# A change to a kernel

A Trainium2 kernel in raw Bass. Each change is traced through the code before it is run; then its result is given, and at the end why.

## The inputs

From the reference program:

~~~python
D_MODEL = 1024
BATCH = 1
SEQ = 256
DEPTH = 2
N_MIXERS = 2
N_ATTN_LAYERS = (DEPTH + 1) // 2
N_MLSTM_LAYERS = DEPTH // 2
DIL_CONFIGS = ((128, 1), (512, 4), (2048, 16))
N_GROUPS = len(DIL_CONFIGS)
ATTN_HEADS = 8
ATTN_HEAD_DIM = 128
ATTN_WIDTH = ATTN_HEADS * ATTN_HEAD_DIM
ATTN_IN_WIDTH = N_GROUPS * 3 * ATTN_WIDTH
ROT_DIM = ATTN_HEAD_DIM // 4
ROPE_THETA = 500000.0
BLOCK = 128
MLSTM_HEADS = 8
MLSTM_QK_DIM = D_MODEL // 2 // MLSTM_HEADS
MLSTM_V_DIM = D_MODEL // MLSTM_HEADS
QK_WIDTH = MLSTM_HEADS * MLSTM_QK_DIM
MLSTM_IN_WIDTH = 2 * QK_WIDTH + 2 * D_MODEL + 2 * MLSTM_HEADS
MLSTM_CHUNK = 64
CONV_WIDTH = 4
D_FF = -(-8 * D_MODEL // (3 * 256)) * 256
RMS_EPS = 1e-6
DEPTH_2 = 4
CTX_LEN = 256
GRID_W = 64
N_MIXERS_2 = 3
N_HEADS = 16
HEAD_DIM = D_MODEL // N_HEADS
ATTN_SCALE = HEAD_DIM ** -0.5
WIN_ROWS_MAX = 8
WIN_COLS = 16
RPB_ROWS = 2 * WIN_ROWS_MAX - 1
RPB_COLS = 2 * WIN_COLS - 1
CONF_KERNEL = 31
SHORT_KERNEL = 3
D_FF_2 = 4 * D_MODEL
def setup_inputs(seed=0):
    out = dict(first_inputs(seed))
    for name, value in second_inputs(seed + 1).items():
        if name != "x":
            out[name + "_2"] = value
    return out
def setup_inputs(seed=0):
    import zlib
    import numpy as np
    out = dict(_drawn_inputs(seed))
    spreads = {}
    factors = {'mlstm_ig_bias': 64.0}
    for name, (base, spread) in spreads.items():
        noise = np.random.default_rng([zlib.crc32(name.encode()), seed]).standard_normal(out[name].shape)
        drawn = base * np.exp(spread * noise) if base else spread * noise
        out[name] = jnp.asarray(drawn.astype(out[name].dtype))
    for name, factor in factors.items():
        out[name] = (out[name] * factor).astype(out[name].dtype)
    return out
~~~

## The kernel

This version passes the check below. Parts that the changes do not touch are left out, as marked.

~~~python
from contextlib import ExitStack
import numpy as np
import concourse.bass as bass
from concourse import mybir
F32 = mybir.dt.float32
F32R = mybir.dt.float32r
I32 = mybir.dt.int32
ALU = mybir.AluOpType
ACT = mybir.ActivationFunctionType
AX = mybir.AxisListType
P = 128
D = 1024
KT = 8
S = 256
# ... lines 15 to 25 left out
ROWS = [("attn_norm", 1), ("mlstm_norm", 1), ("mlstm_head_gain", 1), ("ffn_norm", 2), ("final_norm", 1),
# ... lines 27 to 29 left out
ROW = {}
NROW = 0
for _n, _k in ROWS:
    ROW[_n] = NROW
    NROW += _k
def const_layout():
    at, out = 0, {}
# ... lines 37 to 41 left out
def constants():
    lay, width = const_layout()
    c = np.zeros((P, width), np.float32)
    def put(name, a):
        a = np.asarray(a, np.float32)
        at = lay[name][0]
        c[:a.shape[0], at:at + a.shape[1]] = a
    fold = np.zeros((P, 2))
    for g in range(4):
        fold[32 * g, 0] = fold[32 * g + 1, 1] = 1.0
    put("fold", fold)
    put("ident", np.eye(P))
    put("ones", np.ones((P, P)))
    t = np.arange(S)
    masks = []
    for r, window in ((1, 128), (4, 128), (16, 128)):
        dist = t[:, None] - t[None, :]
        ok = (dist >= 0) & (dist % r == 0) & (dist // r <= window)
        masks.append(np.where(ok, 0.0, NEG))
    put("amask", np.concatenate([m[128:, :] for m in masks] + [m[:128, :128] for m in masks], axis=1))
    col = np.arange(64)
    start = np.clip(col - 8, 0, 48)
    ok = (col[None, :] >= start[:, None]) & (col[None, :] < start[:, None] + 16)
    nm = np.where(ok, 0.0, NEG)
    put("nmask", np.concatenate([nm, nm])[::-1])
    keep = t[:, None] <= t[None, :]
    mm = np.where(keep, 0.0, NEG)
    put("mmask", np.concatenate([mm[:128, :], mm[128:, 128:]], axis=1))
    rot = np.zeros((32, 32))
    for i in range(16):
        rot[16 + i, i] = -1.0
        rot[i, 16 + i] = 1.0
    put("rot", rot)
    put("freq", np.array(ROPE_FREQ + ROPE_FREQ, np.float32)[:, None])
    return c
class Step:
    def matmul(self, *a, **k):
        self.op = lambda e: e.matmul(*a, **k)
    def transpose(self, *a, **k):
        self.op = lambda e: e.transpose(*a, **k)
    def activation(self, *a, **k):
        self.op = lambda e: e.activation(*a, **k)
    def tensor_copy(self, *a, **k):
        self.op = lambda e: e.tensor_copy(*a, **k)
    def tensor_tensor(self, *a, **k):
        self.op = lambda e: e.tensor_tensor(*a, **k)
    def tensor_scalar(self, *a, **k):
        self.op = lambda e: e.tensor_scalar(*a, **k)
    def scalar_tensor_tensor(self, *a, **k):
        self.op = lambda e: e.scalar_tensor_tensor(*a, **k)
# ... lines 92 to 107 left out
class Queue:
    def __init__(self, sem, step=1):
        self.sem, self.n, self.ops, self.seen = sem, 0, [], {}
        self.total = 0
    def wait(self, deps):
        for d in flat(deps):
            sem, v = d
            if self.seen.get(sem.name, 0) < v:
                self.seen[sem.name] = v
                self.ops.append(lambda e, sem=sem, v=v: e.wait_ge(sem, v))
    def go(self, fn, *deps):
        self.wait(deps)
        self.ops.append(step(fn))
        self.total += 1
    def do(self, fn, *deps):
        self.wait(deps)
        self.n += 1
        sem, op = self.sem, step(fn)
        self.total += 1
        self.ops.append(lambda e: op(e).then_inc(sem, 1))
        return (sem, self.n)
    def dma(self, out, in_, sem, *deps):
        self.wait(deps)
        self.ops.append(lambda e: e.dma_start(out, in_).then_inc(sem, 16))
# ... lines 132 to 142 left out
HL = 2
NBANK = 6
def allocate(nc, ctx):
    m = Memory()
    lay, width = const_layout()
    def sb(name, shape, dt=F32, stack=ctx):
        return stack.enter_context(nc.sbuf_tensor(name, shape, dt))
    m.width = lay["amask"][0]
    m.cst = sb("cst", [P, m.width])
    m.PV = sb("PV", [P, KT, NROW])
# ... lines 153 to 157 left out
    m.gb = sb("gb", [8, 2])
    m.stat = sb("stat", [P, 64])
    m.X = sb("X", [P, KT, 512])
    m.raw = [sb(f"raw{i}", [P, 2048]) for i in range(RAW)]
    m.hi = [sb(f"hi{i}", [P, 2048], F32R) for i in range(HL)]
    m.lo = [sb(f"lo{i}", [P, 2048], F32R) for i in range(HL)]
    m.XN = sb("XN", [P, 2, KT, 512], F32R)
    m.SQ = sb("SQ", [P, 2, 512])
    m.SA = sb("SA", [P, 512])
    m.RS = sb("RS", [P, 512])
    m.TN = sb("TN", [P, 2, 512])
# ... lines 169 to 177 stand in the diff
        ("PT1", [P, 2, 3, 384], F32), ("RT", [32, 2, 512], F32))
    m.HF, m.SG = phase(("HF", [P, 2, 22, S], F32R), ("SG", [P, 2, 2, S], F32))
    m.CB, m.QKM, m.VM, m.SO, m.HS, m.WT, m.G8, m.AC, m.HT, m.SG1 = phase(
# ... lines 181 to 201 stand in the diff
def program(m, T, units):
    pe, act, dve, pool = (Queue(m.sem[n]) for n in ("pe", "act", "dve", "pool"))
# ... lines 204 to 210 stand in the diff
    raw_known = set()
    hl_free = [None] * HL
# ... lines 213 to 218 stand in the diff
        assert at < m.width
        return m.cst[0:rows, at:at + w]
    ident, ones = cst("ident"), cst("ones")
    def pv(name, k, i=0):
        r = ROW[name] + i
        return m.PV[:, k, r:r + 1]
    def bank():
        b = state["bank"]
# ... lines 227 to 233 stand in the diff
        raw_count[r] += 16
        sp.dma(m.raw[r][:, 0:n].rearrange("p (k n) -> p k n", k=kt), src, m.sem[f"raw{r}"], raw_free[r])
        landed = (m.sem[f"raw{r}"], raw_count[r])
        if whole:
            ready_at[j] = [landed]
            return
        h = state["halved"] % HL
        state["halved"] += 1
        hl_slot[j] = h
# ... lines 243 to 258 stand in the diff
        n = kt * cols
        if units is not None:
            assert units[j][1:] == (kt, cols, whole)
            if not whole:
                state["last"] = j
            held = sum(not units[i][3] for i in range(state["last"], state["next"]))
            while state["next"] < len(units):
# ... lines 266 to 272 stand in the diff
            return j, m.raw[j % RAW][:, 0:n].rearrange("p (k n) -> p k n", k=kt)
        h = hl_slot.get(j, 0)
        return j, m.hi[h][:, 0:n].rearrange("p (k n) -> p k n", k=kt), \
            m.lo[h][:, 0:n].rearrange("p (k n) -> p k n", k=kt)
    def ready(j, k, kt):
        if units is not None:
            pe.wait([ready_at[j][0 if k < (kt + 1) // 2 else -1]])
    def used(j, tok, whole=False):
        if whole:
            raw_free[j % RAW] = tok
            raw_known.add(j)
        else:
# ... lines 285 to 290 stand in the diff
        todo = list(pend)
        pend.clear()
        for f in todo:
            f()
    def weight(w, k0, kt, c0, cols):
        return w[k0:k0 + kt * P, c0:c0 + cols].rearrange("(k p) n -> p k n", p=P)
    def mm3(out, whi, wlo, xhi, xlo, first, last, signal=False):
        pairs = [(whi, xhi), (whi, xlo), (wlo, xhi)]
        tok = None
        for i, (a, b) in enumerate(pairs):
            f = (lambda e, a=a, b=b, i=i: e.matmul(out, a, b, start=first and i == 0, stop=last and i == 2))
            if (last or signal) and i == 2:
# ... lines 303 to 306 left out
    def beside():
        state["credit"] += state["pace"]
        n, state["pre"] = state["pre"], 0
        if n == 0 and state["credit"] >= 1:
            state["credit"] -= 1
            n = 1
        for _ in range(min(n, state["until"] - mod_next[0])):
            mod_unit()
    def linear(w, k0, kt, c0, cols, xhi, xlo, xtok, evac, adv=1, outer=False):
        j, hi, lo = take(weight(w, k0, kt, c0, cols), kt, cols)
        beside()
        n = xhi(0).shape[-1]
        tiles = list(range(cols // P))
        for group in ([tiles] if outer else [[t] for t in tiles]):
            banks = [bank() for _ in group]
            toks = [None] * len(group)
            for k in range(kt):
                pe.wait([xtok[k]])
# ... lines 325 to 334 left out
    def linear_tok(w, c0, cols, ntt, xtok, evac, adv=1):
        j, hi, lo = take(weight(w, 0, KT, c0, cols), KT, cols)
        beside()
        for t in range(ntt):
            b, acc = bank()
            acc = acc[:, 0:cols]
            for k in range(KT):
                pe.wait([xtok[k]])
# ... lines 343 to 348 left out
            bank_free[b] = evac(t, acc, tok)
            advance(adv)
    def xn(lo, hi):
        return (lambda k: m.XN[:, 0, k, lo:hi]), (lambda k: m.XN[:, 1, k, lo:hi])
    sq_free = [None, None]
    sa_free = [None]
    stat = {"tok": None}
    NP = 6
    def sumsq(src, i, n, tok):
        buf = i % 2
        dst = m.SA[:, 0:n] if i == 0 else m.SQ[:, buf, 0:n]
        a = act.do(lambda e: e.activation(dst, src, ACT.Square), tok, sa_free[0] if i == 0 else sq_free[buf])
        if i == 0:
            stat["sa"] = a
            return
        if i < NP:
            stat["sa"] = pool.do(lambda e: e.tensor_tensor(m.SA[:, 0:n], m.SA[:, 0:n], dst, ALU.add), a, stat["sa"])
            sq_free[buf] = stat["sa"]
            return
        sa = stat["sa"]
        def later():
            if i == NP:
                sa_free[0] = pe.do(lambda e: e.matmul(ps[6][:, 0:n], ones, m.SA[:, 0:n], start=True, stop=False),
                                   sa, bank_free[6])
            stat["tok"] = pe.do(lambda e: e.matmul(ps[6][:, 0:n], ones, dst, start=False, stop=i == KT - 1), a)
            sq_free[buf] = stat["tok"]
# ... lines 375 to 382 stand in the diff
                   stat["tok"], eps_tok, rs_free[0])
        bank_free[6] = t
        return act.do(lambda e: e.activation(out, out, ACT.Exp, scale=-0.5), t)
    rs_free = [None]
    tn_free = [None] * 2
    def halves(dst_hi, dst_lo, src, tok, free=None):
        a = act.do(lambda e: e.activation(dst_hi, src, ACT.Copy), tok, free)
        d = dve.do(lambda e: e.tensor_tensor(dst_lo, src, dst_hi.bitcast(F32), ALU.subtract), a, tok, free)
        return d
    def norm(n, gain, shift=None, fillers=2):
        flush()
        free = (m.sem["pe"], pe.n)
        r = rstd(n, D, m.RS[:, 0:n])
        streams = [(0, n)] if shift is None else [(s * S, (s + 1) * S) for s in range(n // S)]
        split = [None] * KT
        toks = [None] * KT
        for k in range(KT + 1):
            if k < KT:
                buf = k % 2
                hs = []
                for s, (a, b) in enumerate(streams):
                    t = dve.do(lambda e, a=a, b=b, s=s: e.scalar_tensor_tensor(
                        out=m.TN[:, buf, a:b], in0=m.X[:, k, a:b], scalar=gain(k, s), in1=m.RS[:, a:b],
                        op0=ALU.mult, op1=ALU.mult), r, tn_free[buf])
                    hi, tn = m.XN[:, 0, k, a:b], m.TN[:, buf, a:b]
                    if shift is None:
# ... lines 409 to 414 left out
            if k:
# ... lines 416 to 418 left out
                for s, (a, b) in enumerate(streams):
                    hi, lo, tn = m.XN[:, 0, i, a:b], m.XN[:, 1, i, a:b], m.TN[:, buf, a:b]
# ... lines 421 to 429 left out
        state["pre"] += fillers
        return toks
    def residual(j, n, gate, acc, tok, last):
        if gate is None:
            t = dve.do(lambda e: e.tensor_tensor(m.X[:, j, 0:n], acc, m.X[:, j, 0:n], ALU.add), tok)
        else:
            for s in range(n // S):
                t = dve.do(lambda e, s=s: e.scalar_tensor_tensor(
                    out=m.X[:, j, s * S:(s + 1) * S], in0=acc[:, s * S:(s + 1) * S], scalar=gate(j, s),
                    in1=m.X[:, j, s * S:(s + 1) * S], op0=ALU.mult, op1=ALU.add), tok)
        if last:
            sumsq(m.X[:, j, 0:n], j, n, t)
# ... lines 442 to 447 left out
    state["until"] = 48
    state["pace"] = 0.31
    marks = []
    def note(name):
        marks.append((name, pe.total))
    note("setup")
    ld = m.sem["ld"]
    nld = [0]
# ... lines 456 to 469 stand in the diff
    loaded = [(ld, nld[0]), consts]
# ... lines 471 to 490 stand in the diff
    mod_free = [None, None]
    mod_tok = [None] * 4
    gs_tok = [None] * 4
    def mod_unit():
        n = mod_next[0]
# ... lines 496 to 498 left out
        layer, c = n // 24, n % 24
        j, raw = take(weight(T["mod_w_2"][layer], 0, KT, c * 256, 256), KT, 256, True)
        b, acc = bank()
        if units is not None:
            pe.wait(ready_at[j])
        pe.wait([cond[0]])
        for k in range(KT):
            g = 32 * (k % 4)
            f = (lambda e: e.matmul(acc[g:g + 32, 0:256], m.sc[:, k, :], raw[:, k, :], start=k < 4, stop=k >= 4))
            if k < KT - 1:
                pe.go(f)
            else:
                tok = pe.do(f)
        used(j, tok, True)
# ... lines 513 to 518 stand in the diff
                q = pe.do(lambda e: e.matmul(ps[7][:, o:o + 2], m.macc[:, buf, i * P:(i + 1) * P], cst("fold"),
                                             start=True, stop=True),
                          t, consts, bank_free[7] if c == 0 else None)
            mod_free[buf] = q
            if c == 23:
                finish(layer, q)
        pend.append(later)
    def finish(layer, tok):
        r = ROW["mod_b_2"] + 6 * layer
        biased = []
        for i in range(6):
            bias = m.PV[:, :, r + i:r + i + 1].broadcast_to([P, KT, 2])
            biased.append(dve.do(lambda e: e.tensor_tensor(
                m.mod[:, layer, i * KT:(i + 1) * KT, :],
                ps[7][:, i * 16:(i + 1) * 16].rearrange("p (k s) -> p k s", s=2), bias, ALU.add), tok, pv_tok))
        bank_free[7] = biased
        for w, name in ((0, "norm1_g_2"), (1, "norm2_g_2")):
            i = 1 + 3 * w
            r = ROW[name] + layer
            gain = m.PV[:, :, r:r + 1].broadcast_to([P, KT, 2])
            t = dve.do(lambda e, w=w, i=i, gain=gain: e.scalar_tensor_tensor(
                out=m.gs[:, layer, w, :, :], in0=m.mod[:, layer, i * KT:(i + 1) * KT, :], scalar=1.0, in1=gain,
                op0=ALU.add, op1=ALU.mult), biased)
        mod_tok[layer] = t
    def modcol(layer, i):
        return lambda k, s: m.mod[:, layer, i * KT + k, s:s + 1]
    def fill(n):
        for _ in range(n):
            mod_unit()
            flush()
    def drain(n=0):
        while background:
            advance()
            if n:
                mod_unit()
# ... lines 554 to 559 stand in the diff
    sc_tok = act.do(lambda e: e.activation(m.sc[:, :, 0:2], m.PV[:, :, c0:c0 + 2], ACT.Silu), pv_tok, sc_zero)
    cond[0] = sc_tok
    A = m.ang
    arrived = (m.sem["pos"], 16)
    t = dve.do(lambda e: e.tensor_copy(A[:, 0, :], m.pos[:, :]), arrived)
    t = dve.do(lambda e: e.tensor_scalar(A[:, 1, :], A[:, 0, :], cst("freq", 32), None, ALU.mult), t, loaded)
    t = dve.do(lambda e: e.tensor_scalar(A[:, 2, :], A[:, 1, :], float(1.0 / (2.0 * np.pi)), ROUND,
                                         ALU.mult, ALU.add), t)
    t = dve.do(lambda e: e.tensor_scalar(A[:, 2, :], A[:, 2, :], ROUND, None, ALU.subtract), t)
    for part in (TWO_PI_A, TWO_PI_B, TWO_PI_C):
        t = dve.do(lambda e, part=part: e.scalar_tensor_tensor(
            out=A[:, 1, :], in0=A[:, 2, :], scalar=-part, in1=A[:, 1, :], op0=ALU.mult, op1=ALU.add), t)
    t = dve.do(lambda e: e.tensor_scalar(A[:, 1, :], A[:, 1, :], 3.1415925, -3.1415925, ALU.min, ALU.max), t)
    t = dve.do(lambda e: e.scalar_tensor_tensor(out=A[:, 3, :], in0=A[:, 1, :], scalar=-1.0, in1=A[:, 1, :],
                                                op0=ALU.mult, op1=ALU.max), t)
    t = dve.do(lambda e: e.tensor_scalar(A[:, 3, :], A[:, 3, :], -1.0, float(np.pi / 2), ALU.mult, ALU.add), t)
    act.do(lambda e: e.activation(m.rope[:, 0, :], A[:, 3, :], ACT.Sin), t)
    rope_tok = act.do(lambda e: e.activation(m.rope[:, 1, :], A[:, 1, :], ACT.Sin), t)
    tables(LNEXP)
    xhi, xlo = xn(0, S)
    w = T["attn_w_in"][0]
    scale = float(P) ** -0.5
# ... lines 582 to 586 left out
    def attend1(pair, qk_tok, v_tok):
        pbuf = pair % 2
        probs = {}
        def scores(h):
# ... lines 591 to 598 left out
            at = 0
            toks = []
            for n, part in enumerate(parts):
# ... lines 602 to 604 left out
                end = o + width
# ... lines 606 to 623 left out
        def turn(h):
# ... lines 625 to 658 left out
    for pair in range(4):
# ... lines 660 to 662 left out
        for g in range(3):
            for which in range(2):
# ... lines 665 to 672 left out
                def rotate(dst=dst, got=got, qk_tok=qk_tok):
# ... lines 674 to 683 left out
                    bank_free[b] = t1
                    t2 = dve.do(lambda e: e.tensor_tensor(dst[0:32, :, :], dst[0:32, :, :], cos, ALU.mult),
                                tok, got)
                    qk_tok.append(dve.do(lambda e: e.tensor_tensor(dst[0:32, :, :], dst[0:32, :, :], rt,
                                                                   ALU.add), t1, t2))
                pend.append(rotate)
            col = ((g * 3 + 2) * 8 + pair * 2) * P
            def evac(t, acc, tok):
                r = act.do(lambda e: e.activation(m.V1[:, pbuf, t, g, :], acc, ACT.Copy), tok, qk_free[pbuf])
                v_tok.append(r)
                return r
            linear_tok(w, col, 256, 2, xt, evac)
        flush()
        assert not background
        background.append(attend1(pair, qk_tok, v_tok))
    note("attn last")
# ... lines 700 to 703 left out
                return residual(c * 2 + t, n, gate, acc, tok, True)
            linear(wsrc, 0, KT, c * 256, 256, xh, xl, xtok, evac, outer=outer and c == 0)
    note("attn out")
    mh, ml = xn(S, 512)
    grow(mh, ml, otoks, S, None, T["attn_w_out"][0])
    def swiglu(layer):
# ... lines 710 to 716 stand in the diff
        tables(SILU)
        htok = [None] * 22
        note("ffn in")
        sg_free = [None] * 2
        sg_tok = {}
        for j in range(11):
# ... lines 723 to 726 left out
            def evac_u(t, acc, tok):
                buf = j % 2
                r = dve.do(lambda e: e.tensor_tensor(m.SG[:, buf, t, :], acc, m.SG[:, buf, t, :], ALU.mult),
                           tok, sg_tok[t])
                i = 2 * j + t
                htok[i] = halves(m.HF[:, 0, i, :], m.HF[:, 1, i, :], m.SG[:, buf, t, :], r)
                if t == 1:
                    sg_free[buf] = [htok[i - 1], htok[i]]
# ... lines 735 to 742 stand in the diff
            banks = [bank(), bank()]
            for part, (k0, kt) in enumerate(((0, 8), (8, 8), (16, 6))):
                j, hi, lo = take(weight(wo, k0 * P, kt, c * 256, 256), kt, 256)
                beside()
                for t in range(2):
                    acc = banks[t][1][:, 0:S]
                    for k in range(kt):
                        kk = k0 + k
                        pe.wait([htok[kk]])
                        ready(j, k, kt)
                        tok = mm3(acc, hi[:, k, t * P:(t + 1) * P], lo[:, k, t * P:(t + 1) * P],
                                  m.HF[:, 0, kk, :], m.HF[:, 1, kk, :], kk == 0, kk == 21, k == kt - 1)
                    if kk == 21:
                        if t == 0:
# ... lines 757 to 770 stand in the diff
    xhi, xlo = xn(0, S)
    w = T["mlstm_w_in"][0]
    pads = pool.do(lambda e: e.memset(m.CB[:, :, 0:3], 0.0), xt)
    one8 = pool.do(lambda e: e.memset(m.G8[:, 7, :], 1.0), xt)
    vone = pool.do(lambda e: e.memset(m.VM[:, :, :, P:P + 1], 1.0), xt)
    j, hi, lo = take(weight(w, 0, KT, 3072, 16), KT, 16)
    beside()
    gbanks = []
    for i in range(2):
        b, acc = bank()
        for k in range(KT):
            pe.wait([xt[k]])
            ready(j, k, KT)
            tok = mm3(acc[0:8, 0:S], hi[:, k, i * 8:i * 8 + 8], lo[:, k, i * 8:i * 8 + 8], xhi(k), xlo(k),
                      k == 0, k == KT - 1)
        gbanks.append((b, acc, tok))
# ... lines 787 to 789 left out
    z = dve.do(lambda e: e.tensor_scalar(G[:, 0, :], gbanks[1][1][0:8, 0:S], m.gb[:, 1:2], None, ALU.add),
               gbanks[1][2], loaded, xt[KT - 1])
    bank_free[gbanks[1][0]] = z
    az = dve.do(lambda e: e.scalar_tensor_tensor(out=G[:, 1, :], in0=G[:, 0, :], scalar=-1.0,
                                                 in1=G[:, 0, :], op0=ALU.mult, op1=ALU.max), z)
    t = act.do(lambda e: e.activation(G[:, 1, :], G[:, 1, :], ACT.Exp, scale=-1.0), az)
    t = act.do(lambda e: e.activation(G[:, 1, :], G[:, 1, :], ACT.Ln, bias=ones[0:8, 0:1]), t)
# ... lines 797 to 803 left out
    bank_free[gbanks[0][0]] = At
# ... lines 805 to 811 left out
        b, acc = bank()
# ... lines 813 to 820 left out
        bank_free[b] = [t, t2]
# ... lines 822 to 828 left out
    def cells():
# ... lines 830 to 854 left out
        def cell(h):
# ... lines 856 to 870 left out
            sq = [act.do(lambda e: e.activation(m.HT[:, buf, i, :], num[:, i, 0:P], ACT.Square,
                                                scale=st[:, 4 + i:5 + i], accum_out=st[:, 6 + i:7 + i]),
# ... lines 873 to 877 left out
            last = [act.do(lambda e: e.activation(m.HT[:, buf, i, :], num[:, i, 0:P], ACT.Copy,
                                                  scale=st[:, 10 + i:11 + i]), t, sq) for i in range(2)]
# ... lines 880 to 920 left out
            r = dve.do(lambda e: e.tensor_scalar(m.QKM[:, k, :], m.CB[:, k, 0:S], pv("mlstm_conv_w", k, 0),
                                                 pv("mlstm_conv_b", k), ALU.mult, ALU.add), got[t], pads)
# ... lines 923 to 956 left out
    background.append(cells())
# ... lines 958 to 965 left out
    grow(mh, ml, otoks, S, None, T["mlstm_w_out"][0])
    swiglu(1)
    fill(48 - mod_next[0])
    state["until"], state["pace"] = 96, 0.0
    note("between")
    flush()
    r = rstd(S, D, m.RS[:, 0:S])
    for k in range(KT):
# ... lines 974 to 980 stand in the diff
        note("na norm")
        xt = norm(512, lambda k, s: m.gs[:, layer, 0, k, s:s + 1], modcol(layer, 0))
        w = T["na_wqkv_2"][slot]
        start = xt[KT - 1]
        tbs = [m.sem["tb0"], m.sem["tb1"]]
        tb_tok = [None] * 16
        tb_free = [None, None]
        nmask = cst("nmask").unsqueeze(1).broadcast_to([P, 4, 64])
        zero = pool.do(lambda e: e.memset(m.TB[:, :, :, S:512], 0.0), xt)
        def table(i):
            pair, qb = i // 2, i % 2
            buf = i % 2
            rpb = T["na_rpb_2"]
            for hh in range(2):
                h = pair * 2 + hh
                for rr in range(2):
                    base = slot * 7440 + h * 465 + (rr + 6 - 2 * qb) * 31 - 48
                    src = bass.AP(tensor=rpb.tensor, offset=base, ap=[[1, 64], [31, 4], [1, 64]])
                    dst = m.TB[rr * 64:rr * 64 + 64, buf, hh, 0:S].rearrange("p (a c) -> p a c", a=4)
                    pool.dma(dst, src, tbs[buf], start, tb_free[buf])
                    tb_count[buf] += 16
            got = []
            for hh in range(2):
                v = m.TB[:, buf, hh, 0:S].rearrange("p (a c) -> p a c", c=64)
                got.append(pool.do(lambda e: e.tensor_tensor(v, v, nmask, ALU.add),
# ... lines 1006 to 1014 left out
        def attend(group, qt, kt_, vt):
            gb = group % 2
# ... lines 1017 to 1073 left out
            def turn(buf, ready_, blocks, where):
                got = []
                for hh in range(2):
# ... lines 1077 to 1081 left out
                    src = acc[:, :].rearrange("p (k q) -> p k q", q=P)[:, :, ::-1]
# ... lines 1083 to 1135 left out
        for group in range(4):
            gb = group % 2
            qt, kt_, vt = [], [], []
            def evac_q(t, acc, tok):
                r = act.do(lambda e: e.activation(m.QB[:, gb, t, 0:n].rearrange("p (b q) -> p b q", q=P),
                                                  acc.rearrange("p (b q) -> p b q", q=P)[:, :, ::-1], ACT.Copy,
                                                  scale=0.125), tok, in_free[gb])
# ... lines 1143 to 1148 left out
            def evac_v(t, acc, tok):
                r = act.do(lambda e: e.activation(m.VB[:, gb, t, :], acc, ACT.Copy), tok, in_free[gb])
                vt.append(r)
                return r
            xh, xl = xn(0, n)
            linear(w, 0, KT, group * 256, 256, xh, xl, xt, evac_q, adv=2, outer=group == 0)
            xh, xl = xn(0, 512)
            linear(w, 0, KT, 1024 + group * 256, 256, xh, xl, xt, evac_k, adv=2)
            linear_tok(w, 2048 + group * 256, 256, 4, xt, evac_v, adv=2)
            flush()
            drain()
            background.append(attend(group, qt, kt_, vt))
        note("na attn")
        drain(8 if layer == 0 else 0)
        note("na out")
        grow(lambda k: m.OB[:, 0, k, 0:n], lambda k: m.OB[:, 1, k, 0:n], otok, n, modcol(layer, 2),
             T["na_wo_2"][slot])
    tb_count = [0, 0]
    def conformer(layer):
        note("cv norm")
        xt = norm(512, lambda k, s: m.gs[:, layer, 0, k, s:s + 1], modcol(layer, 0))
        xh, xl = xn(0, 512)
        w = T["cv_w1_2"][0]
        note("cv w1")
        tables(SIGMOID)
        pads = [pool.do(lambda e, a=a: e.memset(m.U[:, :, :, a:a + 15], 0.0), xt[KT - 1]) for a in (0, 271)]
# ... lines 1175 to 1197 stand in the diff
                at[t] = act.do(lambda e: e.activation(m.AB[:, c % 2, t, :], acc, ACT.Identity,
                                                      bias=pv("cv_b1_2", 2 * c + t, 0)), tok, ab_free[c % 2])
                return at[t]
            def evac_g(t, acc, tok):
                k = 2 * c + t
                r = act.do(lambda e: e.activation(m.SGM[:, t, :], acc, ACT.Sigmoid,
                                                  bias=pv("cv_b1_2", k, 1)), tok, sg_free[t])
                u = dve.do(lambda e: e.tensor_tensor(
                    m.U[:, k, :, 15:271], m.AB[:, c % 2, t, :].rearrange("p (s t) -> p s t", s=2),
                    m.SGM[:, t, :].rearrange("p (s t) -> p s t", s=2), ALU.mult), r, at[t], pads)
                sg_free[t] = u
                if t == 1:
                    ab_free[c % 2] = u
                ut[k] = u
                return r
            if c == 0:
# ... lines 1214 to 1221 stand in the diff
        while mod_next[0] < 96:
# ... lines 1223 to 1228 stand in the diff
        r = act.do(lambda e: e.activation(m.RS[:, :], ps[6][:, :], ACT.Copy, scale=-1.0 / D), stat["tok"], rs_free[0])
        bank_free[6] = r
        for k in range(KT):
            cv_tok[k] = dve.do(lambda e: e.tensor_tensor(m.CV[:, k, :], m.CV[:, k, :], m.RS[:, :], ALU.add), r, cv_tok[k])
            sumsq(m.CV[:, k, :], k, 512, cv_tok[k])
        flush()
        rs_free[0] = cv_tok[KT - 1]
        r = rstd(512, D, m.RS[:, :])
        free = (m.sem["pe"], pe.n)
        toks = []
        for k in range(KT):
            t = dve.do(lambda e: e.scalar_tensor_tensor(out=m.CV[:, k, :], in0=m.CV[:, k, :], scalar=pv("cv_ln_g_2", k),
                                                        in1=m.RS[:, :], op0=ALU.mult, op1=ALU.mult), r, cv_tok[k])
            t = act.do(lambda e: e.activation(m.CV[:, k, :], m.CV[:, k, :], ACT.Silu, bias=pv("cv_ln_b_2", k)), t)
            toks.append(halves(m.XN[:, 0, k, :], m.XN[:, 1, k, :], m.CV[:, k, :], t, free))
        tables(LNEXP)
        rs_free[0] = toks[-1]
        gate = modcol(layer, 2)
        w2 = T["cv_w2_2"][0]
        note("cv w2")
        for c in range(4):
            def evac(t, acc, tok):
                j = 2 * c + t
                buf = t
                y = act.do(lambda e: e.activation(m.AB[:, 0, buf, :], acc, ACT.Identity, bias=pv("cv_b2_2", j)),
# ... lines 1254 to 1259 left out
    def shortconv(layer):
        note("sc norm")
        xt = norm(512, lambda k, s: m.gs[:, layer, 0, k, s:s + 1], modcol(layer, 0))
# ... lines 1263 to 1265 left out
        pads = [pool.do(lambda e, a=a: e.memset(m.UP[:, :, :, :, a:a + 1], 0.0), xt[KT - 1]) for a in (0, 257)]
# ... lines 1267 to 1294 left out
                r = dve.do(lambda e: e.tensor_scalar(out, m.UP[:, buf, t, :, 0:S], pv("sc_conv_2", k, 0), None,
                                                     ALU.mult), uft[t], pads, co_free[buf])
# ... lines 1297 to 1313 left out
    def mlp(layer, n):
        note("mlp norm")
        xt = norm(n, lambda k, s: m.gs[:, layer, 1, k, s:s + 1], modcol(layer, 3))
# ... lines 1317 to 1324 left out
        def up(q):
            buf = q % 2
            toks = [None] * KT
            for c in range(4):
# ... lines 1329 to 1337 left out
                linear(w1, 0, KT, q * D + c * 256, 256, xh, xl, xt, evac, outer=q + c == 0)
            htok[q] = toks
        def down(q):
            buf = q % 2
            hh, hl = (lambda k: m.H2[:, buf, 0, k, 0:n]), (lambda k: m.H2[:, buf, 1, k, 0:n])
            for c in range(4):
# ... lines 1344 to 1346 left out
                linear(w2, q * D, KT, c * 256, 256, hh, hl, htok[q], evac)
# ... lines 1348 to 1354 left out
    conformer(1)
    mlp(1, 512)
    shortconv(2)
    mlp(2, 512)
    neighbourhood(3, 1, False)
    mlp(3, S)
# ... lines 1361 to 1379 stand in the diff
    with ExitStack() as ctx:
        m = allocate(nc, ctx)
        units, _ = program(m, T, None)
        _, q = program(m, T, units)
        block = ctx.enter_context(nc.Block())
        @block.sync
        def _(e):
            for f in q["sp"].ops:
                f(e)
        @block.tensor
        def _(e):
# ... lines 1391 to 1393 left out
        def _(e):
            for f in q["act"].ops:
                f(e)
        @block.vector
        def _(e):
            for f in q["dve"].ops:
                f(e)
        @block.gpsimd
# ... lines 1402 to 1427 stand in the diff
~~~

## The check

Each version is built for the chip and then run in the instruction-level simulator with its race detector on. The run must end, and the outputs must be finite and agree with the reference within bounds. A version can fail by a data race, a semaphore race, a deadlock, NaN or inf, wrong values, a read of memory that it has not written, or a refusal by the build. The simulator fills memory that was never written with NaN and refuses most reads of bytes that still belong to an earlier tile.

## Change 1, to the kernel above

~~~diff
--- before.py
+++ after.py
@@ -169,9 +169,8 @@
     def phase(*tensors):
         with ExitStack() as st:
             return [sb(n, s, d, st) for n, s, d in tensors]
-    m.amask, m.rope, m.rows, m.xin, m.pos, m.ang = phase(
-        ("amask", [P, 1152], F32), ("rope", [32, 2, S], F32), ("rows", [P, D], F32), ("xin", [P, 2, D], F32),
-        ("pos", [32, S], I32), ("ang", [32, 4, S], F32))
+    m.amask, m.rope, m.pos, m.ang = phase(
+        ("amask", [P, 1152], F32), ("rope", [32, 2, S], F32), ("pos", [32, S], I32), ("ang", [32, 4, S], F32))
     _, _, m.QK, m.V1, m.PB, m.PT1, m.RT = phase(
         ("amask_", [P, 1152], F32), ("rope_", [32, 2, S], F32),
         ("QK", [P, 2, 3, 2, 2, S], F32), ("V1", [P, 2, 2, 3, 256], F32), ("PB", [P, 2, 1152], F32),
@@ -181,21 +180,19 @@
         ("CB", [P, KT, 260], F32), ("QKM", [P, KT, S], F32), ("VM", [P, 2, 8, P + 1], F32), ("SO", [P, KT, S], F32),
         ("HS", [P, 2, S], F32), ("WT", [P, 2, 384], F32), ("G8", [8, 8, S], F32),
         ("AC", [P, 2, 2, 8], F32), ("HT", [P, 2, 2, P], F32), ("SG1", [P, 2, S], F32))
-    _, _, m.cin = phase(("HF_", [P, 2, 22, S], F32), ("SG_", [P, 2, 2, S], F32), ("cin", [P, 2, D], F32))
     m.QB, m.KB, m.VB, m.OB, m.TB, m.PB2, m.PT2 = phase(
         ("QB", [P, 2, 2, 512], F32), ("KB", [P, 2, 2, 512], F32), ("VB", [P, 2, 4, 256], F32),
         ("OB", [P, 2, KT, 512], F32R), ("TB", [P, 2, 2, 512], F32), ("PB2", [P, 2, 2, 512], F32),
         ("PT2", [P, 2, 4, S], F32))
     m.H2, m.RL = phase(("H2", [P, 2, 2, KT, 512], F32R), ("RL", [P, 4, 512], F32))
-    m.U, m.CV, m.AB, m.SGM = phase(
+    m.U, m.CV, m.AB, m.SGM, m.TAP = phase(
         ("U", [P, KT, 2, 286], F32), ("CV", [P, KT, 512], F32), ("AB", [P, 2, 2, 512], F32),
-        ("SGM", [P, 2, 512], F32))
+        ("SGM", [P, 2, 512], F32), ("TAP", [P, 4, 512], F32))
     m.YH, m.CG, m.UP, m.CO = phase(
         ("YH", [P, 2, KT, 512], F32R), ("CG", [P, 2, 2, 512], F32), ("UP", [P, 2, 2, 2, 258], F32), ("CO", [P, 2, 2, 512], F32))
-    m.FO, = phase(("FO", [P, 2, D], F32),)
     m.ps = [ctx.enter_context(nc.psum_tensor(f"ps{i}", [P, 512], F32)) for i in range(8)]
     m.sem = {n: ctx.enter_context(nc.semaphore(f"s_{n}"))
-             for n in ["pe", "act", "dve", "pool", "ld", "x", "ci", "pos", "cst", "tb0", "tb1", "out"]
+             for n in ["pe", "act", "dve", "pool", "ld", "x", "pv", "ci", "pos", "cst", "tb0", "tb1", "out"]
              + [f"raw{i}" for i in range(RAW)]}
     m.lay = lay
     return m
@@ -204,7 +201,7 @@
     sp = Queue(None)
     ps = m.ps
     bank_free = [None] * 8
-    state = {"bank": 0, "unit": 0, "next": 0, "halved": 0, "last": 0, "pre": 0, "pace": 0.0, "credit": 0.0}
+    state = {"bank": 0, "unit": 0, "next": 0, "halved": 0, "last": 0, "pre": 0, "turn": 0, "totals": 0, "pace": 0.0, "credit": 0.0}
     order = []
     raw_free = [None] * RAW
     raw_count = [0] * RAW
@@ -213,6 +210,7 @@
     hl_slot = {}
     ready_at = {}
     background = []
+    apart = []
     pend = []
     def cst(name, rows=P):
         at, w = m.lay[name]
@@ -227,7 +225,7 @@
         state["bank"] = (b + 1) % NBANK
         pe.wait([bank_free[b]])
         return b, ps[b]
-    def bring(j):
+    def bring(j, late):
         src, kt, cols, whole = units[j]
         r = j % RAW
         n = kt * cols
@@ -243,16 +241,23 @@
         raw, hi, lo = m.raw[r], m.hi[h], m.lo[h]
         cuts = [0, (kt + 1) // 2 * cols, n]
         ready_at[j] = []
-        free = []
-        for a, b in zip(cuts, cuts[1:]):
-            t = act.do(lambda e: e.activation(hi[:, a:b], raw[:, a:b], ACT.Copy), landed, hl_free[h])
-            d = dve.do(lambda e: e.tensor_tensor(lo[:, a:b], raw[:, a:b], hi[:, a:b].bitcast(F32), ALU.subtract),
-                       landed, t, hl_free[h])
-            ready_at[j].append(d)
-            free += [t, d]
-        raw_free[r] = free
-        raw_known.add(j)
+        def split():
+            free = []
+            for a, b in zip(cuts, cuts[1:]):
+                t = act.do(lambda e: e.activation(hi[:, a:b], raw[:, a:b], ACT.Copy), landed, hl_free[h])
+                d = dve.do(lambda e: e.tensor_tensor(lo[:, a:b], raw[:, a:b], hi[:, a:b].bitcast(F32), ALU.subtract),
+                           landed, t, hl_free[h])
+                ready_at[j].append(d)
+                free += [t, d]
+            raw_free[r] = free
+            raw_known.add(j)
+        late.append(split)
+    late = []
+    def splits():
+        while late:
+            late.pop(0)()
     def take(src, kt, cols, whole=False):
+        splits()
         j = state["unit"]
         state["unit"] += 1
         order.append((src, kt, cols, whole))
@@ -266,7 +271,9 @@
                 i = state["next"]
                 if i > j and (held + (not units[i][3]) > HL or (i >= RAW and i - RAW not in raw_known)):
                     break
-                bring(i)
+                bring(i, late)
+                if not whole:
+                    splits()
                 held += not units[i][3]
                 state["next"] += 1
         if whole:
@@ -285,6 +292,9 @@
             hl_free[hl_slot.get(j, 0)] = tok
     def advance(n=1):
         for _ in range(n):
+            state["turn"] += 1
+            if apart and state["turn"] % 2 == 0 and next(apart[0], None) is None:
+                apart.pop(0)
             if background and next(background[0], None) is None:
                 background.pop(0)
     def flush():
@@ -375,8 +385,10 @@
         pend.append(later)
     def total(src, i, n, tok):
         def later():
-            stat["tok"] = pe.do(lambda e: e.matmul(ps[6][:, 0:n], ones, src, start=i == 0, stop=i == KT - 1),
-                                tok, bank_free[6] if i == 0 else None)
+            at = state["totals"]
+            state["totals"] += 1
+            stat["tok"] = pe.do(lambda e: e.matmul(ps[6][:, 0:n], ones, src, start=at == 0, stop=at == KT - 1),
+                                tok, bank_free[6] if at == 0 else None)
         pend.append(later)
     def rstd(n, count, out):
         t = act.do(lambda e: e.activation(out, ps[6][:, 0:n], ACT.Ln, bias=m.eps[:, 0:1], scale=1.0 / count),
@@ -456,14 +468,10 @@
     def load(out, in_, q=act):
         q.dma(out, in_, ld)
         nld[0] += 16
-    sp.dma(m.xin[:, :, :], T["x"][0].rearrange("(t p) d -> p t d", p=P), m.sem["x"])
+    sp.dma(m.X[:, :, 0:S], T["x"], m.sem["x"])
     sp.dma(m.cst[:, :], T["consts"][:, 0:m.width], m.sem["cst"])
-    for name, k in ROWS:
-        src = T[name]
-        r = ROW[name]
-        load(m.rows[r:r + k, :], src)
-    load(m.gb[:, 0:1], T["mlstm_ig_bias"].rearrange("a h -> h a"))
-    load(m.gb[:, 1:2], T["mlstm_fg_bias"].rearrange("a h -> h a"))
+    sp.dma(m.PV[:, :, :], T["params"], m.sem["pv"])
+    load(m.gb[:, :], T["gate_bias"])
     load(m.amask[:, :], T["consts"][:, m.width:m.width + 1152])
     sp.dma(m.pos[:, :], T["positions"].broadcast_to([32, S]), m.sem["pos"])
     consts = (m.sem["cst"], 16)
@@ -471,20 +479,8 @@
     x_in, c_in = (m.sem["x"], 16), (m.sem["ci"], 16)
     eps_tok = dve.do(lambda e: e.memset(m.eps[:, :], 1e-6))
     for j in range(KT):
-        b, acc = bank()
-        for t in range(2):
-            tok = pe.do(lambda e: e.transpose(acc[:, t * P:(t + 1) * P], m.xin[:, t, j * P:(j + 1) * P], ident),
-                        x_in, consts)
-        t = dve.do(lambda e: e.tensor_copy(m.X[:, j, 0:S], acc[:, 0:S]), tok)
-        bank_free[b] = t
-        sumsq(m.X[:, j, 0:S], j, S, t)
-    pv_tok = None
-    for k in range(KT):
-        b, acc = bank()
-        t = pe.do(lambda e: e.transpose(acc[:, 0:NROW], m.rows[0:NROW, k * P:(k + 1) * P], ident[0:NROW, 0:NROW]),
-                  loaded)
-        pv_tok = dve.do(lambda e: e.tensor_copy(m.PV[:, k, :], acc[:, 0:NROW]), t)
-        bank_free[b] = pv_tok
+        sumsq(m.X[:, j, 0:S], j, S, x_in)
+    pv_tok = (m.sem["pv"], 16)
     c0 = ROW["c_2"]
     sc_zero = dve.do(lambda e: e.memset(m.sc[:, :, :], 0.0))
     flush()
@@ -513,6 +509,7 @@
         buf = n % 2
         t = act.do(lambda e: e.activation(m.macc[:, buf, :], acc[:, 0:256], ACT.Copy), tok, mod_free[buf])
         bank_free[b] = t
+        splits()
         def later():
             for i in range(2):
                 o = (2 * c + i) * 2
@@ -554,6 +551,7 @@
                 n -= 1
             flush()
     note("attn norm")
+    dve.wait([pv_tok, x_in])
     tables(LNEXP)
     xt = norm(S, lambda k, s: pv("attn_norm", k))
     tables(SILU)
@@ -710,7 +708,7 @@
         note("ffn")
         xt = norm(S, lambda k, s: pv("ffn_norm", k, layer))
         if layer == 1:
-            pool.dma(m.cin[:, :, :], T["ctx_2"][0].rearrange("(t p) d -> p t d", p=P), m.sem["ci"], xt)
+            pool.dma(m.X[:, :, S:512], T["ctx_2"], m.sem["ci"], xt)
         xhi, xlo = xn(0, S)
         w = T["ffn_w_in"][layer]
         wo = T["ffn_w_out"][layer]
@@ -735,8 +733,6 @@
                 return r
             linear(w, 0, KT, j * 256, 256, xhi, xlo, xt, evac_g, outer=j == 0)
             linear(w, 0, KT, DFF + j * 256, 256, xhi, xlo, xt, evac_u)
-            if layer == 1 and j == 4:
-                background.append(enter_ctx())
         tables(LNEXP)
         note("ffn out")
         for c in range(4):
@@ -757,14 +753,6 @@
                             flush()
                         bank_free[banks[t][0]] = residual(c * 2 + t, S, None, acc, tok, True)
                 used(j, tok)
-    def enter_ctx():
-        for j in range(KT):
-            b, acc = bank()
-            for t in range(2):
-                tok = pe.do(lambda e: e.transpose(acc[:, t * P:(t + 1) * P], m.cin[:, t, j * P:(j + 1) * P], ident),
-                            c_in, consts)
-            bank_free[b] = dve.do(lambda e: e.tensor_copy(m.X[:, j, S:512], acc[:, 0:S]), tok)
-            yield True
     swiglu(0)
     note("mlstm")
     xt = norm(S, lambda k, s: pv("mlstm_norm", k))
@@ -974,7 +962,7 @@
         t = dve.do(lambda e: e.scalar_tensor_tensor(out=m.X[:, k, 0:S], in0=m.X[:, k, 0:S],
                                                     scalar=pv("final_norm", k), in1=m.RS[:, 0:S],
                                                     op0=ALU.mult, op1=ALU.mult), r)
-        sumsq(m.X[:, k, :], k, 512, t)
+        sumsq(m.X[:, k, :], k, 512, [t, c_in])
     rs_free[0] = t
     def neighbourhood(layer, slot, ctx_out):
         n = 512 if ctx_out else S
@@ -1175,23 +1163,43 @@
         ab_free = [None, None]
         cv_tok = [None] * KT
         ut = {}
-        def convolve(engines, tiles):
+        def shifted(k):
+            return m.CV[:, k, :].rearrange("p (s t) -> p s t", s=2)
+        def convolve(tiles):
             r = {}
-            out = {k: m.CV[:, k, :].rearrange("p (s t) -> p s t", s=2) for k in tiles}
             for i in range(31):
-                for q, k in zip(engines, tiles):
+                for k in tiles:
+                    out = shifted(k)
                     if i == 0:
-                        r[k] = q.do(lambda e: e.tensor_scalar(out[k], m.U[:, k, :, 0:S], pv("cv_dw_2", k, 0),
-                                                              pv("cv_dwb_2", k), ALU.mult, ALU.add), ut[k], pads)
+                        r[k] = dve.do(lambda e: e.tensor_scalar(out, m.U[:, k, :, 0:S], pv("cv_dw_2", k, 0),
+                                                                pv("cv_dwb_2", k), ALU.mult, ALU.add), ut[k], pads)
                     else:
-                        r[k] = q.do(lambda e: e.scalar_tensor_tensor(
-                            out=out[k], in0=m.U[:, k, :, i:i + S], scalar=pv("cv_dw_2", k, i), in1=out[k],
+                        r[k] = dve.do(lambda e: e.scalar_tensor_tensor(
+                            out=out, in0=m.U[:, k, :, i:i + S], scalar=pv("cv_dw_2", k, i), in1=out,
                             op0=ALU.mult, op1=ALU.add), r[k])
                     if i == 30:
                         cv_tok[k] = r[k]
                         total(m.CV[:, k, :], k, 512, r[k])
-                    if q is dve:
-                        yield True
+                    yield True
+        def convolve_apart(tiles):
+            for k in tiles:
+                while k not in ut:
+                    yield True
+                out = shifted(k)
+                sums = act.do(lambda e: e.activation(out, m.U[:, k, :, 0:S], ACT.Identity, scale=pv("cv_dw_2", k, 0),
+                                                     bias=pv("cv_dwb_2", k)), ut[k], pads)
+                for i in range(1, 31):
+                    buf = i % 4
+                    tap = m.TAP[:, buf, :].rearrange("p (s t) -> p s t", s=2)
+                    t = act.do(lambda e: e.activation(tap, m.U[:, k, :, i:i + S], ACT.Copy, scale=pv("cv_dw_2", k, i)),
+                               tap_free[buf])
+                    sums = tap_free[buf] = pool.do(lambda e: e.tensor_tensor(out, out, tap, ALU.add), t, sums)
+                    if i == 30:
+                        cv_tok[k] = sums
+                        total(m.CV[:, k, :], k, 512, sums)
+                    yield True
+        tap_free = [None] * 4
+        apart.append(convolve_apart((1, 3)))
         for c in range(4):
             at = {}
             def evac_a(t, acc, tok):
@@ -1214,8 +1222,8 @@
                 sg_free = [None, None]
             linear(w, 0, KT, c * 256, 256, xh, xl, xt, evac_a, adv=5, outer=c == 0)
             linear(w, 0, KT, 1024 + c * 256, 256, xh, xl, xt, evac_g, adv=5)
-            background.append(convolve((dve, dve), (2 * c, 2 * c + 1)))
-            for _ in range(12):
+            background.append(convolve((2 * c,) if c < 2 else (2 * c, 2 * c + 1)))
+            for _ in range((4, 6, 8, 10)[c]):
                 mod_unit()
                 advance(3)
                 flush()
@@ -1223,6 +1231,8 @@
             mod_unit()
             advance(3)
             flush()
+        while apart:
+            advance()
         drain()
         tables(LNEXP)
         note("cv ln")
@@ -1361,19 +1371,14 @@
     note("final")
     flush()
     r = rstd(S, D, m.RS[:, 0:S])
-    fo = []
     for k in range(KT):
-        buf = k % 2
         t = dve.do(lambda e: e.scalar_tensor_tensor(out=m.X[:, k, 0:S], in0=m.X[:, k, 0:S], scalar=pv("final_g_2", k),
                                                     in1=m.RS[:, 0:S], op0=ALU.mult, op1=ALU.mult), r)
-        b, acc = bank()
-        for i in range(2):
-            tok = pe.do(lambda e, i=i: e.transpose(acc[:, i * P:(i + 1) * P], m.X[:, k, i * P:(i + 1) * P], ident), t)
-        t = act.do(lambda e: e.activation(m.FO[:, :, k * P:(k + 1) * P],
-                                          acc[:, 0:S].rearrange("p (i d) -> p i d", i=2), ACT.Copy), tok)
-        bank_free[b] = t
-    sp.dma(T["out"][0].rearrange("(t p) d -> p t d", p=P), m.FO[:, :, :], m.sem["out"], t)
-    sp.wait([(m.sem["out"], 16)])
+        half, end = divmod(k, KT // 2)
+        if end == KT // 2 - 1:
+            at = half * KT // 2
+            sp.dma(T["out"][:, at:k + 1, :], m.X[:, at:k + 1, 0:S], m.sem["out"], t)
+    sp.wait([(m.sem["out"], 32)])
     note("end")
     return order, {"marks": marks, "pe": pe, "act": act, "dve": dve, "pool": pool, "sp": sp}
 def build(nc, T):
@@ -1402,26 +1407,26 @@
         def _(e):
             for f in q["pool"].ops:
                 f(e)
-_INS = ["x", "positions", "attn_norm", "attn_w_in", "attn_w_out", "mlstm_norm", "mlstm_w_in", "mlstm_conv_w",
-        "mlstm_conv_b", "mlstm_ig_bias", "mlstm_fg_bias", "mlstm_head_gain", "mlstm_w_out", "ffn_norm", "ffn_w_in",
-        "ffn_w_out", "final_norm", "c_2", "ctx_2", "c_ctx_2", "mod_w_2", "mod_b_2", "norm1_g_2", "norm2_g_2",
-        "mlp_w1_2", "mlp_w2_2", "na_wqkv_2", "na_wo_2", "na_rpb_2", "cv_w1_2", "cv_b1_2", "cv_dw_2", "cv_dwb_2",
-        "cv_ln_g_2", "cv_ln_b_2", "cv_w2_2", "cv_b2_2", "sc_win_2", "sc_conv_2", "sc_wout_2", "final_g_2"]
-_AS_ROWS = {name: k for name, k in ROWS}
+_INS = ["positions", "attn_w_in", "attn_w_out", "mlstm_w_in", "mlstm_w_out", "ffn_w_in", "ffn_w_out", "mod_w_2",
+        "mlp_w1_2", "mlp_w2_2", "na_wqkv_2", "na_wo_2", "na_rpb_2", "cv_w1_2", "cv_w2_2", "sc_win_2", "sc_wout_2"]
+def feature_major(a):
+    return np.ascontiguousarray(np.asarray(a).reshape(-1, KT, P).transpose(2, 1, 0))
+def lay_out(inputs):
+    arrays = {name: np.ascontiguousarray(inputs[name]) for name in _INS}
+    arrays["x"] = feature_major(inputs["x"])
+    arrays["ctx_2"] = feature_major(inputs["ctx_2"])
+    arrays["params"] = feature_major(np.concatenate([np.asarray(inputs[n]).reshape(k, D) for n, k in ROWS]))
+    arrays["gate_bias"] = np.ascontiguousarray(np.concatenate([inputs["mlstm_ig_bias"], inputs["mlstm_fg_bias"]]).T)
+    arrays["consts"] = constants()
+    return arrays
 def kernel(**inputs):
     import concourse.bacc as _bacc
     from concourse.bass_utils import run_bass_kernel_spmd as _run
     nc = _bacc.Bacc("TRN2", target_bir_lowering=False, num_devices=1)
-    arrays, T = {}, {}
-    for name in _INS:
-        a = np.ascontiguousarray(inputs[name])
-        if name in _AS_ROWS:
-            a = a.reshape(_AS_ROWS[name], D)
-        arrays[f"in_{name}"] = a
-        T[name] = nc.dram_tensor(f"in_{name}", a.shape, mybir.dt.from_np(a.dtype), kind="ExternalInput").ap()
-    arrays["in_consts"] = constants()
-    T["consts"] = nc.dram_tensor("in_consts", arrays["in_consts"].shape, F32, kind="ExternalInput").ap()
-    T["out"] = nc.dram_tensor("out_0", (1, S, D), F32, kind="ExternalOutput").ap()
+    arrays = lay_out(inputs)
+    T = {n: nc.dram_tensor(f"in_{n}", a.shape, mybir.dt.from_np(a.dtype), kind="ExternalInput").ap()
+         for n, a in arrays.items()}
+    T["out"] = nc.dram_tensor("out_0", (P, KT, S), F32, kind="ExternalOutput").ap()
     build(nc, T)
-    r = _run(nc, [arrays], core_ids=[0])
-    return r.results[0]["out_0"]
+    r = _run(nc, [{f"in_{n}": a for n, a in arrays.items()}], core_ids=[0])
+    return np.ascontiguousarray(r.results[0]["out_0"].transpose(2, 1, 0)).reshape(1, S, D)
~~~

### Trace

1. The diff, in order:
- `phase`: `rows`, `xin`, `cin`, `FO` go; `pos` and `ang` move down; `TAP` [P,4,512] joins the conformer phase; semaphore `pv` is new.
- `state`: `turn` and `totals`; new list `apart`.
- `bring`/`take`: splits of raw into hi/lo are deferred in `late`.
- `advance`: steps `apart` on even turns.
- `total`: start/stop on PSUM bank 6 by count.
- Setup: x goes by DMA into `m.X[:, :, 0:S]`, `params` into `m.PV`, `gate_bias` into `m.gb`; 16 X transposes and 8 PV transposes go.
- `mod_unit`: `splits()` after its ACT copy. `dve.wait([pv_tok, x_in])` before the first norm.
- `swiglu`: ctx DMA straight to `m.X[:, :, S:512]`, `enter_ctx` gone; the sumsq in "between" waits `c_in`.
- Conformer: tiles 1 and 3 on ACT and Pool through `TAP`.
- Final: two output DMAs, wait 32. Host: layouts.

2. Layouts. `feature_major` turns (256,1024) into (256,8,128), then (128,8,256): X[p,k,t] = x[t,128k+p], as the transposes gave. `params` becomes (128,8,NROW), matching `m.PV`. `gate_bias` is (2,8) transposed to (8,2), matching `gb` [8,2]. The output is reversed with the same transpose. All agree.

3. Phase aliasing. `QK` starts after amask and rope. One pbuf is 3*2*2*256*4 = 12288 bytes. `pos` and `ang` used to sit behind rows+xin = 12288 bytes, under pbuf 1; now they are bytes 0..5119, under pbuf 0, which pair 0 writes at once. Can an evacuation overwrite `ang` before the two `ACT.Sin` reads? The evacuation needs a PE result. The printed setup shows no earlier `take`, so the first weight split is queued on ACT after the Sins; PE waits for the DVE half, which waits for that ACT op. ACT is strict FIFO. On the printed lines this closes for either evacuating engine.

4. `TAP` lies at 18304+16384+8192+4096 = 46976 up to 55168, below the NA phase's 81920, so space does not grow. Under it is `H2` buf 1, read by PE in `down`. The first ACT write follows the wait on `ut[k]`, which rests on conformer matmuls later in PE order. The skill says matmuls complete in program order. Closed.

5. Deferred splits. Non-whole `take` splits at once; whole `take` leaves them until `splits()` in `mod_unit` or the next `take`. `ready_at[j]` is filled before any `ready(j,...)`, because that unit must first be taken and `take` begins with `splits()`. Raw slot reuse for i > j needs `i - RAW in raw_known`, which is now set only in `split`. Closed.

6. Tap ring. i=1,2,3,4 use bufs 1,2,3,0; i=5 writes buf 1 after `tap_free[1]`, the Pool add of i=1. At i=30 buf 2 waits for i=26. The first tap of tile 3 (buf 1) waits for tile 1's i=29. Pool waits `t` and `sums`. Copy with a pointer scale is printed elsewhere in `cell`. Pool touches SBUF only.

7. Totals. Each of 8 tiles calls `total` once; counts 0..7 give one start and one stop. Could the last `total` be left in `pend`, since `while apart: advance()` has no flush and `drain` flushes only while `background` is non-empty? Where `linear` advances is left out; at 5 per tile, c ends at advances 32, 70, 114, 164. The apart generator waits about 7 even turns for `ut[1]` and takes 60 more, ending near advance 134, inside c=3, with flushes after it. Background needs 32+32+63+63 = 190 calls and starts later, so it outlasts it. No loss appears there.

8. ctx. Only columns 0:S are used before, so the DMA to 256:512 conflicts with nothing. ACT waits `c_in` before Square; later DVE reads follow through PE and `rstd`. Output: k=3 sends tiles 0..3, k=7 tiles 4..7, each after the DVE token; 32 is the full sum of both increments.

9. Waits removed with the setup transposes. PE formerly met `x_in, consts` at its first transpose and `loaded` at the PV ones. What does PE now run first? `sumsq(m.X[:, j, 0:S], j, S, x_in)` for j=0..7:
- j=0: ACT Square into `SA`, after x ≥ 16.
- j=1..5: Square into `SQ`, Pool adds into `SA`.
- j=6: pends `e.matmul(ps[6][:, 0:n], ones, m.SA[:, 0:n], start=True, stop=False)` with deps `sa, bank_free[6]`, the second None.
- j=7: pends `matmul(ps[6]..., ones, dst, ...)` with dep `a`.
The setup `flush()` issues these three ones-matmuls (j=6 issues two).

10. `ones = cst("ones")` is a slice of `m.cst`, written by `sp.dma(m.cst[:, :], T["consts"][:, 0:m.width], m.sem["cst"])`. Is the `cst` wait implied by another path? PE waits the Pool token of j=5 and the ACT tokens of j=6 and j=7. Pool waits ACT only. ACT waits `x_in` only, semaphore `x`; its own `load` DMAs carry no wait. The DVE memsets of `eps` and `sc` wait for nothing and PE does not wait for them. No chain touches `cst`.

11. Could x landing imply cst landing? The x DMA is issued first and cst second on SP. The Trainium skill (DMA: Bandwidth & Descriptors) states that DMAs are not ordered by sharing a queue and only the full completion count shows that data landed. Here even issue order points the wrong way. Could an unseen line add the wait? `consts` is defined at line 469, and everything from there to the `flush()` at line 490 is printed; `sumsq`, `flush`, `wait` and `do` are printed too. The added `dve.wait([pv_tok, x_in])` is another engine, later, and not on `cst`. Nothing orders the stationary read against the DMA write.

12. Weighing. Step 9's read is unordered on every schedule and is at PE's first instructions, before any other new access. The Squares and Pool adds may take long enough for the constants to land, so values may come out right, but the ordering is absent and the race detector looks for just that. Had they not landed, the same read would meet unwritten bytes. Forecast: a data race on `m.cst` between the SP constants DMA and the first ones-matmul.

Verdict before the run: it fails with a data race (chance of passing: 6 in 100).

### Result

The version failed with a data race.

~~~text
RaceCondition: Single-core race (core 0)
READ(cst) without proper synchronization with prior op WRITE(cst) that updates s_cst to 16, but this READ only waited on s_cst >= 0. The prior op is SDMA packets on HWDGE queue of SP (qSPDynamicHW) engines 0,1,2,3,4,5,6,7,8,9,10,11,12,13,14,15 (#1 on engine 0).
Prior Instruction I-53 :  SP DMACopy out=[dt.float32@cst_set:[[739, 128], [1, 739]]] in=[dt.float32@in_consts_set:[[1891, 128], [1, 739]]] queue=qSPDynamicHW mode=Copy oob_is_err=True cce_op=AluOpType.bypass single_packet=False ant_dge_precooked=True  update:S[s_cst]+=16
Current Instruction I-1809 :  PE Matmult wait:S[s_pool]>=5 out=[dt.float32@ps6_set:[[512, 128], [1, 256]]] in=[dt.float32@SA_set:[[512, 128], [1, 256]], dt.float32@cst_set+128:[[739, 128], [1, 128]]] start_tensor_calc=True stop_tensor_calc=False tile_size=(128, 128) tile_position=(0, 0)  update:S[s_pe]++1
~~~

## Trying a fix

Step 9 of the trace, with steps 10 and 11, already found this fault: I-1809 is the first ones-matmul into `ps[6]`, reading `ones` at `cst_set+128`. Its wait is `s_pool>=5`, for the five Pool adds, while I-53 raises `s_cst` to 16. PE needs `consts` before the setup `flush()`.

~~~diff
--- before.py
+++ after.py
@@ -482,4 +482,5 @@
         sumsq(m.X[:, j, 0:S], j, S, x_in)
     pv_tok = (m.sem["pv"], 16)
+    pe.wait([consts])
     c0 = ROW["c_2"]
     sc_zero = dve.do(lambda e: e.memset(m.sc[:, :, :], 0.0))
~~~

The setup `sumsq` calls only pend their matmuls, so the new wait enters the PE queue before `flush()` issues them, and it covers later PE reads of `cst`. The constants DMA has no dependency, so no cycle arises. PE also lost `loaded`, but its first `linear` unit waits for a DVE split queued after the DVE wait on `loaded`. The remaining risk is a second fault in the conformer's ACT and Pool path or in left-out lines. Chance of passing: 86 in 100.

The patched version passed the check.

The run confirms that PE now waits for the constants before the three setup matmuls; the patched version was not run on a chip. The patch cures the fault, because the wait counts the whole DMA increment. It keeps all of change 1 and gives up only PE's freedom to start before the constants land. The try's point about `loaded` needs the first `linear`, in the left-out lines, to come after the printed setup.

## Why change 1 failed

The rule is that every engine that reads the bytes of a DMA issued by SP needs a path of waits that shows that DMA complete, as one to its full completion count does. It comes from the code and from the Trainium skill (DMA: Bandwidth & Descriptors).

Before the change, PE met `consts` at its first setup transpose. The matmuls in `sumsq` name no wait on `consts`; that one wait stood earlier in the PE queue and so covered the later reads of `m.cst` on PE.

On a chip, if the constants landed late, the sums of squares would use stale bytes. How often that would occur was not run.

The trace in hindsight. The forecast was right, and steps 9 to 11 decided it. One clause is false: step 5 says that `raw_known` is now set only in `split`, but `used` also adds to it for whole units. Another is false as well: step 12 puts the read before any other new access, but the ACT Squares of `m.X`, which now wait on `x_in` directly, come earlier. Neither touches the forecast. Step 10 is also wrong that Pool waits for ACT only and that ACT waits for `x_in` only: from its second add on, Pool also waits for its own previous add through `stat["sa"]`, and from j=3 on, ACT also waits for a Pool add through `sq_free`. None of these waits reaches `cst`, so the conclusion of step 10 holds.

Step 3 rested on there being no earlier `take` out of sight, and step 7 on where `linear` advances, whose lines are left out. The patched version keeps both regions unchanged and passed, which settles both doubts for the simulator only.

To carry over. When setup instructions are deleted, list the semaphore waits they carried for their engine, and for each later operand on that engine that a DMA writes, constants included, find the path of waits that now reaches that DMA's full count.
